# A change to a kernel

A Trainium2 kernel in raw Bass. Each change is traced through the code before it is run; then its result is given, and at the end why.

## The inputs

From the reference program:

~~~python
D_MODEL = 1024
BATCH = 1
SEQ = 256
DEPTH = 2
N_MIXERS = 2
CONV_WIDTH = 3
ATTN_GROUPS = ((128, 1), (512, 4), (2048, 16))
N_GROUPS = len(ATTN_GROUPS)
HEADS_PER_GROUP = 5
HEAD_DIM = 64
ATTN_WIDTH = N_GROUPS * HEADS_PER_GROUP * HEAD_DIM
ROPE_THETA = 10000.0
D_FF = 2816
N_EXPERTS = 8
TOP_K = 2
D_FF_EXPERT = 2816
RMS_EPS = 1e-6
N_EVEN = (DEPTH + 1) // 2
N_ODD = DEPTH // 2
CTX_LEN = 256
GRID_W = 64
N_EVEN_2 = (DEPTH + 1) // 2
N_ODD_2 = DEPTH // 2
EPS = 1e-6
ML_HEADS = 4
ML_DQK = 128
ML_DV = 128
ML_CHUNK = 64
ML_QK_W = ML_HEADS * ML_DQK
ML_W = ML_HEADS * ML_DV
ML_GATES = 4 * ML_HEADS
GLA_HEADS = 4
GLA_DK = 64
GLA_DV = 128
GLA_LR = 16
GLA_TAU = 16.0
GLA_CHUNK = 32
GLA_QK_W = GLA_HEADS * GLA_DK
GLA_W = GLA_HEADS * GLA_DV
MIX_W = ML_W + GLA_W
IN_SIZES = (ML_QK_W, ML_QK_W, ML_W, ML_W, ML_GATES, GLA_QK_W, GLA_QK_W, GLA_W, GLA_W, 2 * GLA_LR)
IN_WIDTH = sum(IN_SIZES)
RW_HEAD = 64
RW_HEADS = D_MODEL // RW_HEAD
RW_DECAY_LR = 64
RW_A_LR = 64
def setup_inputs(seed=0):
    out = dict(first_inputs(seed))
    for name, value in second_inputs(seed + 1).items():
        if name != "x":
            out[name + "_2"] = value
    return out
def setup_inputs(seed=0):
    import zlib
    import numpy as np
    out = dict(_drawn_inputs(seed))
    spreads = {}
    factors = {'ffn_conv_b_2': 6.811,
     'ev_conv_b_2': 33.261,
     'ev_gla_b_2': 4.989,
     'ev_head_g_2': 64.0,
     'rw_w1_2': 8.0,
     'rw_w2_2': 8.0,
     'rw_a0_2': 4.938,
     'rw_a1_2': 5.036,
     'rw_a2_2': 4.935}
    for name, (base, spread) in spreads.items():
        noise = np.random.default_rng([zlib.crc32(name.encode()), seed]).standard_normal(out[name].shape)
        drawn = base * np.exp(spread * noise) if base else spread * noise
        out[name] = jnp.asarray(drawn.astype(out[name].dtype))
    for name, factor in factors.items():
        out[name] = (out[name] * factor).astype(out[name].dtype)
    return out
~~~

## The kernel

This version passes the check below. Parts that the changes do not touch are left out, as marked.

~~~python
import numpy as np
import concourse.bass as bass
from concourse import mybir
F32 = mybir.dt.float32
I32 = mybir.dt.int32
U32 = mybir.dt.uint32
ALU = mybir.AluOpType
ACT = mybir.ActivationFunctionType
AX = mybir.AxisListType
P = 128
D = 1024
KD = D // P
S = 256
T = 2 * S
F = 2816
KF = F // P
# ... lines 17 to 19 left out
EPS = 1e-6
RING = 11
UT = 16
EXPERT_UNITS = (2 * KF * KD + KF * KD) // UT
LAT = slice(S, T)
CTX = slice(0, S)
GRID_W = 64
CH = 64
NB = T // P
# ... lines 29 to 34 left out
    at, out = 0, {}
# ... lines 36 to 46 left out
WIDE = 512
class Signal:
    def __init__(self, nc, name):
        self.sem = nc.alloc_semaphore(name)
        self.base = 0
    def at(self, n):
        return self.base + n
class Share:
    def __init__(self, sem, base):
        self.sem, self.base = sem, base
    def at(self, n):
        return self.base + n
class Link:
    def __init__(self, signal, eng):
        self.s, self.eng, self.n, self.turn, self.per = signal, eng, 0, None, 0
# ... lines 62 to 70 left out
    def mark(self, ins):
        ins.then_inc(self.s.sem, 1)
        self.n += 1
    def wait(self):
        self.eng.wait_ge(self.s.sem, self.value())
# ... lines 76 to 79 left out
    def close(self):
        self.s.base += self.n
class Kernel:
    def __init__(self, nc, aps):
# ... lines 84 to 86 left out
        self.X = sb("X", [P, KD, T])
        self.H = sb("H", [P, KD, T])
        self.W = sb("W", [P, 16384])
# ... lines 90 to 94 left out
        self.sm = sb("sm", [P, 512])
        self.ps = nc.alloc_psum_tensor("ps", [P, 8, 512], F32)
        c = lambda i, n=1: self.const[:, i * P:(i + n) * P]
        self.ident, self.ones, self.prot = c(0), c(1), c(2)
# ... lines 99 to 101 left out
        self.spread = sb("spread", [P, 744])
        self.hat = sb("hat", [P, 4, P])
# ... lines 104 to 106 left out
        self.unit = 0
        sig = lambda n: Signal(nc, n)
        self.mm = sig("matmul_done")
# ... lines 110 to 115 left out
        self.dvel = sig("dve_order")
# ... lines 117 to 127 left out
    def shared(self, name, n):
        if name not in self.by_name:
            self.by_name[name] = Signal(self.nc, name)
        s = self.by_name[name]
        s.base += n
        return Share(s.sem, s.base - n)
    def v(self, name, i=0, n=1):
        s = VEC[name].start + i
        return self.vec[:, s:s + n]
    def slot(self, u):
# ... lines 138 to 145 stand in the diff
            order += [(1, v), (1, v + 1)]
# ... lines 147 to 156 stand in the diff
            if kind == 0 and 1 <= u < seven:
                self.product[u] = n
# ... lines 159 to 161 left out
            tiles = range(u * UT, min(u * UT + UT, len(owner))) if kind == 0 else ()
# ... lines 163 to 171 left out
        self.total = n
    def at(self, u):
        return self.place[0, u]
# ... lines 175 to 179 left out
def plan(owner):
# ... lines 181 to 193 left out
def gemm(k, pe, n_out, kt, rhs, out, before, signals, first=0, turn=None, rounds=0, plan=None, ada=None, ready=None,
         abreast=1, shared_bank=False, more=None):
    at_first = [o * kt + kk for kk in range(kt) for o in range(abreast)]
    for i in [first + t for t in at_first] + list(range(first + abreast * kt, first + n_out * kt)):
        o, kk = divmod(i - first, kt)
        u, p = divmod(i, UT)
        at = u if plan is None else plan.at(u)
# ... lines 201 to 209 left out
        mm = pe.matmul(out(o), lhsT=k.ring[:, k.slot(at), p * P:(p + 1) * P], rhs=rhs(kk),
                       start=kk == 0 and not (shared_bank and o % 2), stop=kk == kt - 1, skip_group_check=shared_bank)
# ... lines 212 to 216 left out
class Modulation:
    def __init__(self, k, groups, c, width, bank, done=None):
        self.k, self.groups, self.c, self.width, self.bank = k, groups, c, width, bank
        self.done = done or k.mm
        self.units = groups * KD // 4
        self.at = 7 if width == 1 else 22
        part = self.at + 32
        first = 0 if width == 1 else 312
        self.spread = k.spread[:, first:first + KD * part].rearrange("p (k n) -> p k n", k=KD)
# ... lines 226 to 239 left out
class Several:
    def __init__(self, *each):
        self.each = each
        self.units = sum(m.units for m in each)
        self.done = each[0].done if each else None
    def unit(self, pe, place, v):
        for m in self.each:
            if v < m.units:
                return m.unit(pe, place, v)
            v -= m.units
class Filling:
    def __init__(self, k, ada, place):
        self.k, self.ada, self.place, self.given = k, ada, place, 0
        self.done, self.base = ada.done, ada.done.base
        self.done.base += ada.units
# ... lines 255 to 258 left out
    def refill(self, sp, first=0, n=None):
# ... lines 260 to 264 left out
    def wait(self, eng, n=None):
        eng.wait_ge(self.done.sem, self.base + (self.ada.units if n is None else n))
# ... lines 267 to 273 left out
            def unit(u):
                sp.dma_start(k.ring[:, u, :], k.a["weights"][u]).then_inc(k.w_in[u], 16)
            sp.dma_start(k.vec[:, :], k.a["vectors"]).then_inc(vec_in.sem, 16)
            unit(0)
            sp.dma_start(k.X[:, :, LAT], k.a["tokens"][:, :, LAT]).then_inc(k.dma.sem, 16)
# ... lines 279 to 314 left out
    def __init__(self, k, ada, rows, tail):
        self.k, self.ada, self.rows, self.tail = k, ada, rows, tail
        self.copied, self.turned, self.taken = (k.shared("modulation_" + n, 1) for n in ("copied", "turned", "taken"))
        self.n = ada.width * ada.groups
    def scalar(self, act):
        act.activation(self.rows, self.k.ps[:, self.ada.bank, :], ACT.Copy).then_inc(self.copied.sem, 1)
# ... lines 321 to 329 left out
    def vector(self, dve):
        k = self.k
        link = Link(k.dvel, dve)
        dve.wait_ge(self.turned.sem, self.turned.at(1))
        self.tail(dve, link, k.ps[:, 5, 0:4 * self.n].rearrange("p (s o h) -> p o s h", s=4, h=self.ada.width))
        link.close()
        dve.sem_inc(self.taken.sem, 1)
# ... lines 337 to 347 left out
def finish1(k, ada, i, rows, late=None):
# ... lines 349 to 353 left out
        own = min(ada.groups, 6)
# ... lines 355 to 371 left out
def ada1(k, bank, groups=6, done=None):
    return Modulation(k, groups, 0, 1, bank, done)
def ada2(k, bank, done=None):
    return Modulation(k, 12, 8, 2, bank, done)
class Rms:
    COLUMNS, SPREAD = 4, 5
    def __init__(self, k, name, blocks, at, squares=KD):
        self.k, self.blocks = k, blocks
        self.squares = k.shared(f"{name}_squares", squares)
        self.sums, self.mean, self.root, self.inverse, self.spread = (
            k.shared(f"{name}_{n}", 1) for n in ("sums", "mean", "root", "inverse", "spread"))
        self.own = slice(min(blocks), max(blocks) + 1)
        self.r = k.sm[:, at:at + NB]
        self.first = True
    def add_up(self, pe, x, blocks):
        for n, b in enumerate(blocks):
            mm = pe.matmul(self.k.ps[:, self.COLUMNS, b:b + 1], lhsT=x[:, n * P:(n + 1) * P], rhs=self.k.ones[:, 0:1],
                           start=self.first, stop=True, skip_group_check=True)
            self.first = False
        return mm
    def invert(self, dve):
        own = self.own
        dve.wait_ge(self.sums.sem, self.sums.at(1))
        dve.tensor_scalar(self.r[:, own], self.k.ps[:, self.COLUMNS, own], 1.0 / D, EPS, ALU.mult, ALU.add).then_inc(self.mean.sem, 1)
        dve.wait_ge(self.root.sem, self.root.at(1))
        dve.reciprocal(self.r[:, own], self.r[:, own]).then_inc(self.inverse.sem, 1)
        dve.wait_ge(self.spread.sem, self.spread.at(1))
    def take_root(self, act):
        act.wait_ge(self.mean.sem, self.mean.at(1))
        act.activation(self.r[:, self.own], self.r[:, self.own], ACT.Sqrt).then_inc(self.root.sem, 1)
# ... lines 402 to 407 left out
class ContextSums:
    def __init__(self, k):
        self.k = k
        self.tiles = [k.W[:, 12288 + S * i:12288 + S * (i + 1)] for i in range(KD)]
        self.squares, self.added, self.sums = (k.shared(f"context_{n}", c) for n, c in (("squares", KD), ("added", KD - 1), ("sums", 1)))
        self.kept = k.sm[:, 420:422]
    def scalar(self, act):
        for i in range(KD):
            act.activation(self.tiles[i], self.k.X[:, i, CTX], ACT.Square).then_inc(self.squares.sem, 1)
    def pool(self, pool):
        for i in range(1, KD):
# ... lines 419 to 421 left out
            pool.tensor_tensor(self.tiles[0], self.tiles[0], self.tiles[i], ALU.add).then_inc(self.added.sem, 1)
    def tensor(self, pe):
        k = self.k
        pe.wait_ge(self.added.sem, self.added.at(KD - 1))
        for b in range(2):
            mm = pe.matmul(k.ps[:, 3, b:b + 1], lhsT=self.tiles[0][:, b * P:(b + 1) * P], rhs=k.ones[:, 0:1], start=True, stop=True)
        mm.then_inc(self.sums.sem, 1)
    def vector(self, dve):
        dve.wait_ge(self.sums.sem, self.sums.at(1))
        dve.tensor_copy(self.kept, self.k.ps[:, 3, 0:2])
class Beside(Rms):
    def __init__(self, k, cols, sq, total):
        super().__init__(k, "beside", range(cols.start // P, cols.stop // P), 400)
        self.added = k.shared("beside_added", KD - 2)
        n = cols.stop - cols.start
        self.sq, self.total = [x[:, 0:n] for x in sq], total[:, 0:n]
    def square(self, act, o, src):
        if o >= 2:
            act.wait_ge(self.added.sem, self.added.at(max(1, o - 2)))
        act.activation(self.sq[o % 2], src, ACT.Square).then_inc(self.squares.sem, 1)
    def add(self, pool):
        for o in range(1, KD - 1):
            pool.wait_ge(self.squares.sem, self.squares.at(o + 1))
            if o > 1:
                pool.wait_ge(self.added.sem, self.added.at(o - 1))
            pool.tensor_tensor(self.total, self.sq[0] if o == 1 else self.total, self.sq[o % 2], ALU.add)\
                .then_inc(self.added.sem, 1)
    def add_tiles(self, pe):
        pe.wait_ge(self.added.sem, self.added.at(KD - 2))
# ... lines 451 to 456 stand in the diff
        self.halves = [(h, c) for h, c in enumerate((CTX, LAT)) if c.start >= cols.start and c.stop <= cols.stop]
        self.normed, self.h = k.shared("normed", KD), k.shared("input_ready", KD)
    def tensor(self, pe):
        self.rms.add_tiles(pe)
        self.rms.to_all(pe)
    def vector(self, dve):
        k, cols = self.k, self.cols
        self.rms.invert(dve)
        for i in range(KD):
            dve.tensor_tensor(k.H[:, i, cols], k.X[:, i, cols], k.ps[:, Rms.SPREAD, cols], ALU.mult).then_inc(self.normed.sem, 1)
    def scalar(self, act):
        k = self.k
        self.rms.take_root(act)
        for i in range(KD):
            act.wait_ge(self.normed.sem, self.normed.at(i + 1))
            for h, c in self.halves:
                ins = act.activation(k.H[:, i, c], k.H[:, i, c], ACT.Identity, scale=self.scale(i, h), bias=self.shift(i, h))
            ins.then_inc(self.h.sem, 1)
# ... lines 475 to 518 stand in the diff
        self.g, self.pairs = g, pairs
        self.paired, self.first_spread, self.changed = k.shared("paired", 1), k.shared("first_spread", 1), k.shared("changed", KD)
        self.before = k.sm[:, 400:404]
        self.six, self.context, self.part = k.sm[:, 402:408], k.sm[:, 420:422], k.sm[:, 416:418]
        self.sums_of_x = k.sm[:, 408:412]
    def tensor(self, pe):
        k, rms = self.k, self.rms
        pe.wait_ge(self.paired.sem, self.paired.at(1))
        rms.add_up(pe, self.pairs[0], rms.blocks)
        pe.wait_ge(rms.squares.sem, rms.squares.at(2 * KD))
        rms.add_up(pe, self.pairs[KD - 1], rms.blocks).then_inc(rms.sums.sem, 1)
# ... lines 530 to 534 left out
    def vector(self, dve):
        k, rms, part = self.k, self.rms, self.part
        columns = k.ps[:, Rms.COLUMNS, :]
        link = Link(k.dvel, dve)
        dve.tensor_scalar(rms.r[:, 0:2], self.context, 1.0 / D, EPS, ALU.mult, ALU.add)
        total = self.pairs[0]
        for i in range(1, KD - 1):
            dve.wait_ge(rms.squares.sem, rms.squares.at(2 * i + 2))
# ... lines 543 to 553 left out
        spread = k.ps[:, Rms.SPREAD, :]
# ... lines 555 to 568 left out
        k, rms = self.k, self.rms
# ... lines 570 to 582 left out
def parts2(k, layer, which):
    m, v = k.mod2, 3 * which
    return lambda t, h: m[:, layer, (v + 1) * 8 + t, h:h + 1], lambda t, h: m[:, layer, v * 8 + t, h:h + 1]
class Gate:
    def __init__(self, k, layer, which, cols):
        self.k, self.layer, self.which, self.cols = k, layer, which, cols
        self.g = k.sm[:, 0:16].rearrange("p (t h) -> p t h", h=2)
        self.known = k.shared("gate_known", 1)
        self.halves = [(h, c) for h, c in enumerate((CTX, LAT)) if c.start >= cols.start and c.stop <= cols.stop]
    def vector(self, dve):
        v = 3 * self.which + 2
        dve.tensor_tensor(self.g, self.k.mod2[:, self.layer, v * 8:v * 8 + 8, :],
                          self.k.v("norm_g2", self.layer * 32 + (2 * self.which + 1) * 8, 8).unsqueeze(2).to_broadcast([P, 8, 2]),
                          ALU.mult).then_inc(self.known.sem, 1)
    def out(self, act, Y, o, src):
        act.wait_ge(self.known.sem, self.known.at(1))
        for h, c in self.halves:
            own = slice(c.start - self.cols.start, c.stop - self.cols.start)
# ... lines 601 to 630 left out
    n_out, h, units = 24, S // 2, 12
# ... lines 632 to 634 left out
    unit_done, out_done, signals, total = p.unit_done, p.out_done, p.signals, p.total
    done = {("C21", 0): 8, ("C12", 0): 8, ("first", 0): 2}
    for n, name in enumerate(("S1", "S3", "S2", "S4")):
        done[name, 1] = n + 1
    for n, name in enumerate(("T1", "T3", "T2", "T4")):
        done[name, 0] = n + 5
# ... lines 641 to 647 left out
    seven = Seven(k, p, k.H[:, :, LAT], S, (n_out + 8) * S, done)
    seven.top = lambda u: Z[:, CONV_ORDER[2 * u], h:S]
    seven.bottom = lambda u: Z[:, CONV_ORDER[2 * u + 1], :]
# ... lines 651 to 654 left out
            sp.dma_start(k.X[:, :, CTX], k.a["tokens"][:, :, CTX]).then_inc(k.dma.sem, 16)
# ... lines 656 to 664 left out
                pe.wait_ge(k.act.sem, k.act.at(done["first", u - 1]))
# ... lines 666 to 692 left out
                dve.wait_ge(k.act.sem, k.act.at(done["first", u]))
# ... lines 694 to 723 left out
def stage_out_residual(k, x, gate, rms, finishes, context=None):
    nc = k.nc
    unit_done, out_done, signals, total = plan([i // KD for i in range(8 * KD)])
# ... lines 727 to 767 left out
        self.k, self.plan, self.h, self.done = k, plan, n // 2, done
        h = self.h
        self.B = lambda a, b: B[:, 4 * a - 4:4 * a, h * b - h:h * b]
        free = [at]
# ... lines 772 to 774 left out
        self.T = [None] + [take(4 * h).rearrange("p (k t) -> p k t", k=4) for _ in range(4)]
        self.S = [take(4 * WIDE).rearrange("p (s n) -> p s n", s=4) for _ in range(2)]
        self.x1, self.u2, self.u3, self.c12 = ([take(h), take(h)] for _ in range(4))
        self.up = [take(n), take(n)]
# ... lines 779 to 788 left out
        k, S, T, B, done = self.k, self.S[u % 2], self.T, self.B, self.done
        A = self.quarter(u)
        place = self.plan.at(u)
# ... lines 792 to 796 left out
        after = lambda name, u: pe.wait_ge(k.dve.sem, k.dve.at(done[name, u]))
# ... lines 798 to 816 left out
        k, T, B, done = self.k, self.T, self.B, self.done
# ... lines 818 to 824 left out
        k, S, done = self.k, self.S[u % 2], self.done
        A = self.quarter(u)
        place = self.plan.at(u)
# ... lines 828 to 837 left out
        k, done, h = self.k, self.done, self.h
# ... lines 839 to 856 left out
    owner = [t // KD for t in range(2 * KF * KD)] + [2 * KF + t // KF for t in range(KD * KF)]
    p = Plan(owner, ada.units, seven=KF)
    unit_done, out_done, signals, total = p.unit_done, p.out_done, p.signals, p.total
# ... lines 860 to 862 left out
    done = {("A", 0): 9}
    for n, name in enumerate(("S1", "S3", "S2", "S4")):
        done[name, 1] = n + 1
    for n, name in enumerate(("T1", "T3", "T2", "T4")):
        done[name, 0] = n + 5
# ... lines 868 to 880 left out
    seven = Seven(k, p, k.H[:, :, LAT], S, 7680, done)
# ... lines 882 to 891 left out
                pe.wait_ge(k.act.sem, k.act.at(done["first", u - 1]))
# ... lines 893 to 939 left out
                    dve.wait_ge(k.act.sem, k.act.at(done["first", u]))
# ... lines 941 to 968 left out
def stage_attention(k, pre, ada):
    nc = k.nc
    W = k.W
# ... lines 972 to 981 left out
    owner = [t // KD for t in range(16 * KD)] + [16 + u for u in range(4) for _ in range(UT)]
# ... lines 983 to 1198 left out
class Moe:
    def __init__(self, k):
        W = k.W
# ... lines 1202 to 1347 left out
class Slot:
    def __init__(self, k, moe, turn, mm, act, dve, weights, landed):
# ... lines 1350 to 1352 left out
        W = k.W
# ... lines 1354 to 1659 left out
class SecondSlots:
    def __init__(self, k, moe, gate, unit0):
        self.k, self.moe, self.gate, self.unit0 = k, moe, gate, unit0
        self.uses = [len(range(s, EXPERT_UNITS, 4)) for s in range(4)]
        self.side = k.W[:, 8192:16384].rearrange("p (s n) -> p s n", s=4)
# ... lines 1665 to 1688 left out
    def scalar(self, act):
        self.turns(act, lambda t: self.slot(t).scalar(act))
    def vector(self, dve):
        self.turns(dve, lambda t: self.slot(t).vector(
            dve, dve.value_load(self.moe.over[0:1, bass.ds(t, 1)], min_val=0, max_val=2 * NE - 1), self.gate))
def stage_square(k, cols, Y, gate, rms):
    nc = k.nc
    n = cols.stop - cols.start
    unit_done, out_done, signals, total = plan([i // KD for i in range(8 * KD)])
    with nc.Block() as block:
# ... lines 1699 to 1702 left out
        def _(pe):
            def before(o):
# ... lines 1705 to 1713 stand in the diff
        @block.scalar
        def _(act):
            for o in range(8):
                act.wait_ge(k.mm.sem, k.mm.at(out_done[o]))
                rms.square(act, o, k.ps[:, o % 4, 0:n])
                gate.out(act, Y, o, k.ps[:, o % 4, 0:n]).then_inc(k.act.sem, 1)
# ... lines 1720 to 1733 stand in the diff
    rows = S // GRID_W
    gate = Gate(k, layer, 1, cols)
    def up(dve, f):
        dve.wait_ge(k.mm.sem, k.mm.at(out_done[2 * f + 1]))
        dve.wait_ge(k.act.sem, k.act.at(f + 1))
        dve.tensor_tensor(A[:, f, :], k.ps[:, (2 * f + 1) % 4, 0:n], conv[:, f % 2, 0:n],
                          ALU.mult).then_inc(k.dve.sem, 1)
    with nc.Block() as block:
# ... lines 1742 to 1745 left out
        def _(pe):
            pre.tensor(pe)
            def before(o):
                if o >= 4:
# ... lines 1750 to 1756 stand in the diff
                    pe.wait_ge(k.act.sem, k.act.at(KF + o - 3))
                if o == 7 and finish:
# ... lines 1759 to 1764 stand in the diff
            gate.vector(dve)
            link = Link(k.dvel, dve)
            for f in range(KF):
                y, x = conv[:, f % 2, 0:n], k.ps[:, (2 * f) % 4, 0:n]
                w = lambda a, b: k.v("fcw", layer * 9 * KF + (3 * a + b) * KF + f)
                dve.wait_ge(k.mm.sem, k.mm.at(out_done[2 * f]))
# ... lines 1771 to 1789 left out
                    else:
                        ins.then_inc(k.dve.sem, 1)
# ... lines 1792 to 1797 stand in the diff
        @block.gpsimd
        def _(pool):
# ... lines 1800 to 1802 left out
        def _(act):
# ... lines 1804 to 1807 left out
            for o in range(8):
                act.wait_ge(k.mm.sem, k.mm.at(out_done[down0 + o]))
# ... lines 1810 to 1812 left out
                gate.out(act, Y, o, k.ps[:, o % 4, 0:n]).then_inc(k.act.sem, 1)
                if o == 5 and finish:
                    act.wait_ge(k.mm.sem, k.mm.at(unit_done[p.place[1, ada.units - 1]]))
# ... lines 1816 to 1824 left out
class Even:
    def __init__(self, k):
        W = k.W
# ... lines 1828 to 1839 left out
        free = lambda i: W[:, 10240 + i * T:10240 + (i + 1) * T]
        self.rows, self.w2, self.I, self.F, self.e, self.B = (self.gate[:, i, :] for i in range(6))
        self.L = [[free(0), free(1)], [free(2), free(3)]]
def stage_even_project(k, ev, pre, slots):
    nc = k.nc
    n_out = 21
    owner = [i // KD for i in range(n_out * KD)]
    unit_done, out_done, signals, total = plan(owner)
# ... lines 1848 to 1857 left out
    with nc.Block() as block:
# ... lines 1859 to 1865 left out
        def _(pe):
# ... lines 1867 to 1873 left out
            def before(o):
# ... lines 1875 to 1914 left out
        def _(dve):
# ... lines 1916 to 1951 left out
            def decays(j):
                one = k.ones[:, 0:1]
                for z in range(2):
                    L, C = ev.L[j][z], ev.C[j][z]
# ... lines 1956 to 2059 left out
def stage_even_mix(k, ev, done):
# ... lines 2061 to 2087 left out
    with nc.Block() as block:
# ... lines 2089 to 2228 left out
        def _(act):
            def decay(n):
                j, l, z = steps[n]
                C, E, D = ev.C[j][z], mx.E[n % 2], mx.D[n % 2]
# ... lines 2233 to 2298 left out
            def scale(i):
                act.wait_ge(sem["rstd"], 1 if i < EARLY else 2)
                for t in range(NB):
                    y = ev.qk[:, order[i], block_at(t)]
                    ins = act.activation(y, y, ACT.Copy, scale=ev.rstd[:, 4 * i + t:4 * i + t + 1])
                ins.then_inc(sem["scaled_act"], 1)
# ... lines 2305 to 2359 left out
            def scale(i):
                pool.wait_ge(sem["rstd"], 1 if i < EARLY else 2)
                y = ev.qk[:, order[i], :].rearrange("p (b d) -> p b d", b=NB)
                pool.tensor_tensor(y, y, ev.rstd[:, 4 * i:4 * i + 4].unsqueeze(2).to_broadcast([P, NB, P]),
                                   ALU.mult).then_inc(sem["scaled_pool"], 1)
# ... lines 2365 to 2370 left out
        def _(dve):
# ... lines 2372 to 2423 left out
            def normalise(u):
                h, z = divmod(u, 2)
                dve.wait_ge(sem["av"], u + 1)
                both = ps[:, 2:4, 0:258].rearrange("p a (t c) -> p a t c", t=2)
# ... lines 2428 to 2448 left out
            def inverse(i):
# ... lines 2450 to 2488 left out
def halves_of(x):
    return [x[:, 0:T], x[:, T:2 * T]]
def block2_even(k, slots):
    both = slice(0, T)
    ev = Even(k)
    first = AfterFirst(k, *parts2(k, 0, 0), [k.W[:, T * i:T * (i + 1)] for i in range(KD)], lambda t: k.v("final_g", t))
    done = stage_even_project(k, ev, first, slots)
# ... lines 2496 to 2508 stand in the diff
    XX = k.W[:, 0:4096].rearrange("p (o t) -> p o t", o=KD)
    XB = [k.W[:, 4096 * (b + 1):4096 * (b + 2)].rearrange("p (o t) -> p o t", o=KD) for b in range(2)]
    out = k.W[:, 12288:14336].rearrange("p (o t) -> p o t", o=4)
    owner = [i // KD for i in range(27 * KD)]
    unit_done, out_done, signals, total = plan(owner)
# ... lines 2514 to 2519 stand in the diff
        def _(sp):
            refill(k, sp, unit_done, 14, ahead=14)
        @block.tensor
        def _(pe):
            pre.tensor(pe)
            for n in range(6):
                first_o = 0 if n == 0 else last[n - 1] + 1
# ... lines 2527 to 2540 stand in the diff
                if quarter % 2 == 0:
                    pieces = [(x[:, 1:S], h[:, 0:S - 1])]
# ... lines 2543 to 2547 left out
                dve.wait_ge(turned.sem, turned.at(i + 1))
                for n, (a, b) in enumerate(pieces):
                    dve.tensor_tensor(a, a, b, ALU.add).then_inc(shifted.sem, 1)
            def mixed(n, i):
# ... lines 2552 to 2566 stand in the diff
                for i in range(KD):
                    mixed(n, i)
        @block.gpsimd
        def _(pool):
# ... lines 2571 to 2583 stand in the diff
                act.wait_ge(k.mm.sem, k.mm.at(out_done[o]))
                act.activation(k.X[:, 2 * (o - 24):2 * (o - 24) + 2, CTX],
                               k.ps[:, o % 4, :].rearrange("p (a t) -> p a t", a=2), f).then_inc(k.act.sem, 1)
            act.wait_ge(k.mm.sem, k.mm.at(out_done[26]))
            act.activation(k.X[:, 5, CTX], k.ps[:, 2, LAT], ACT.Sigmoid).then_inc(k.act.sem, 1)
# ... lines 2589 to 2594 left out
class Scan:
    TILES = 8
    SA, U, Y = (3, 4), (5, 6), 7
    def __init__(self, k):
# ... lines 2599 to 2607 left out
        blocks = lambda x: x.rearrange("p (n t) -> p n t", t=CH)
# ... lines 2609 to 2654 left out
def stage_rwkv(k):
# ... lines 2656 to 2658 left out
    E = float(np.exp(-0.5))
# ... lines 2660 to 2702 left out
            def place(z, i):
                c = sc.chunk(z, i)
                return c, c // 2, half(c % 2)
# ... lines 2706 to 3148 left out
def block2_rwkv(k, pre):
    stage_rwkv_project(k, pre)
# ... lines 3151 to 3161 stand in the diff
    first, second, third, fourth = ada1(k, 6, 4), ada1(k, 6, 8), ada1(k, 6), ada1(k, 7, done=k.between)
    fifth = ada2(k, 6, done=k.between)
    beside = lambda at: Beside(k, LAT, halves_of(k.W[:, at:at + 2 * T]), k.W[:, at + 2 * T:at + 3 * T])
# ... lines 3165 to 3168 left out
    finish = finish1(k, second, 1, k.W[:, 0:WIDE], late=0)
# ... lines 3170 to 3185 left out
def tiles(w):
    kk, n = w.shape
    kp, np_ = -(-kk // P) * P, -(-n // P) * P
    if (kp, np_) != (kk, n):
        w = np.pad(w, ((0, kp - kk), (0, np_ - n)))
    return w.reshape(kp // P, P, np_ // P, P).transpose(2, 0, 1, 3)
# ... lines 3192 to 3200 left out
    w = np.pad(w, ((0, 0), (0, np_ - n)))
    return w.reshape(KD, P, np_ // 256, 256).transpose(2, 1, 0, 3).reshape(-1, P, KD * 256)
def wide_units(w):
    n = w.shape[1]
    return w.reshape(2, 4, P, n // WIDE, WIDE).transpose(3, 0, 2, 1, 4).reshape(-1, P, 4 * WIDE)
def woven(own, *more):
    more = np.concatenate(more)
    return np.stack([more[u] if kind else own[u] for kind, u in weave(len(own), len(more))])
def cols(v):
    return np.ascontiguousarray(v).reshape(-1, P).T
def swiglu_units(g, u, d):
    gu = np.stack([tiles(g), tiles(u)], axis=1).reshape(-1, P, P)
    return units(np.concatenate([gu, tiles(d).reshape(-1, P, P)]))
# ... lines 3214 to 3226 left out
def layout(i):
# ... lines 3228 to 3234 left out
    for g in range(NE // 4):
        e = slice(4 * g, 4 * g + 4)
        up = np.stack([i["moe_w_gate"][0, e], i["moe_w_up"][0, e]], axis=2)
        up = up.reshape(4, 2, 4, P, 2, F // S, S).transpose(5, 1, 0, 3, 2, 4, 6)
# ... lines 3239 to 3259 left out
    rows, bias = np.zeros((D, P), np.float32), np.zeros((P, 1), np.float32)
    bg = i["ev_b_gates_2"][0]
    for z in range(2):
        rows[:, 32 * z:32 * z + 16] = glr[:, 16 * z:16 * z + 16]
        for n, at in enumerate((64 + 32 * z, 80 + 32 * z)):
            c = slice(8 * z + 4 * n, 8 * z + 4 * n + 4)
            rows[:, at:at + 4], bias[at:at + 4, 0] = mg[:, c], bg[c]
    up = lambda l: np.split(i["ffn_w_up_2"][l], 2, axis=1)
    parts += [units(tiles(np.concatenate([rows, mq, mk, gq, gk, mo, gg], axis=1))),
              moving(np.concatenate([mv, gv], axis=1)),
              units(tiles(i["ev_w_out_2"][0])),
              woven(swiglu_units(*up(0), i["ffn_w_down_2"][0]), wide_units(i["w_mod_2"][1]))]
    h64 = lambda w: np.pad(w, ((0, 0), (0, 64)))
    parts += [units(tiles(np.concatenate([i["rw_w_rkv_2"][0, 0], i["rw_w_rkv_2"][0, 1], i["rw_w_rkv_2"][0, 2],
                                          i["rw_w1_2"][0, 0], i["rw_w1_2"][0, 1], h64(i["rw_a1_2"][0]),
                                          i["rw_g1_2"][0]], axis=1))),
              units(tiles(i["rw_w_o_2"][0])),
              swiglu_units(*up(1), i["ffn_w_down_2"][1])]
# ... lines 3278 to 3317 left out
def kernel(**inputs):
# ... lines 3319 to 3323 left out
    aps = {n: nc.dram_tensor(n, a.shape, mybir.dt.from_np(a.dtype), kind="ExternalInput").ap() for n, a in arrays.items()}
    aps["out"] = nc.dram_tensor("out", (P, KD, S), F32, kind="ExternalOutput").ap()
# ... lines 3326 to 3329 left out
~~~

## The check

Each version is built for the chip and then run in the instruction-level simulator with its race detector on. The run must end, and the outputs must be finite and agree with the reference within bounds. A version can fail by a data race, a semaphore race, a deadlock, NaN or inf, wrong values, a read of memory that it has not written, or a refusal by the build. The simulator fills memory that was never written with NaN and refuses most reads of bytes that still belong to an earlier tile.

## Change 1, to the kernel above

~~~diff
--- before.py
+++ after.py
@@ -138,8 +138,8 @@
         return (self.unit + u) % RING
     def landed(self, u):
         return 16 * ((self.unit + u) // RING + 1)
-def weave(units, more):
-    order, v = [], 0
+def weave(units, more, early=0):
+    order, v = [(1, i) for i in range(early)], early
     for u in range(units):
         order.append((0, u))
         while v + 2 <= min(more, more * (u + 1) // (units - 2 if units > 2 * KD else units)):
@@ -147,10 +147,10 @@
             v += 2
     return order + [(1, i) for i in range(v, more)]
 class Plan:
-    def __init__(self, owner, more=0, seven=0):
+    def __init__(self, owner, more=0, seven=0, early=0):
         self.product = {}
         self.units = -(-len(owner) // UT)
-        self.order = weave(self.units, more)
+        self.order = weave(self.units, more, early)
         self.place = {x: i for i, x in enumerate(self.order)}
         self.unit_done, self.out_done, self.signals, n = [], {}, set(), 0
         for kind, u in self.order:
@@ -451,6 +451,53 @@
         self.add_up(pe, self.total, self.blocks)
         pe.wait_ge(self.squares.sem, self.squares.at(KD))
         self.add_up(pe, self.sq[1], self.blocks).then_inc(self.sums.sem, 1)
+class Ahead(Beside):
+    SUMS = 7
+    def __init__(self, k, cols, sq, total, xy, yy):
+        super().__init__(k, cols, sq, total)
+        n = cols.stop - cols.start
+        self.cols, self.n = cols, n
+        self.crossed, self.cross_sums = k.shared("crossed", 4), k.shared("cross_sums", 1)
+        self.xy, self.yy = [x[:, 0:n] for x in xy], [x[:, 0:n] for x in yy]
+        self.first_cross = True
+    def cross(self, dve, link, o, Y):
+        y = Y[:, o, 0:self.n]
+        at = 2 if o == 0 else o % 2
+        for t, x in ((self.xy, self.k.X[:, o, self.cols]), (self.yy, y)):
+            ins = dve.tensor_tensor(t[at], x, y, ALU.mult)
+            if o == KD - 1:
+                ins.then_inc(self.crossed.sem, 1)
+            else:
+                link.mark(ins)
+        if 1 <= o < KD - 1:
+            link.wait()
+            for t in (self.xy, self.yy):
+                ins = dve.tensor_tensor(t[2], t[2], t[at], ALU.add)
+                if o == KD - 2:
+                    ins.then_inc(self.crossed.sem, 1)
+                else:
+                    link.mark(ins)
+        if o < KD - 2:
+            link.wait()
+    def cross_up(self, pe, x, at):
+        for n, b in enumerate(self.blocks):
+            mm = pe.matmul(self.k.ps[:, self.SUMS, at + b:at + b + 1], lhsT=x[:, n * P:(n + 1) * P], rhs=self.k.ones[:, 0:1],
+                           start=self.first_cross, stop=True, skip_group_check=True)
+            self.first_cross = False
+        return mm
+    def add_totals(self, pe):
+        pe.wait_ge(self.added.sem, self.added.at(KD - 2))
+        self.add_up(pe, self.total, self.blocks)
+        pe.wait_ge(self.crossed.sem, self.crossed.at(2))
+        self.cross_up(pe, self.xy[2], 0)
+        self.cross_up(pe, self.yy[2], NB)
+    def add_last(self, pe):
+        pe.wait_ge(self.squares.sem, self.squares.at(KD))
+        self.add_up(pe, self.sq[1], self.blocks).then_inc(self.sums.sem, 1)
+        pe.wait_ge(self.crossed.sem, self.crossed.at(3))
+        self.cross_up(pe, self.xy[1], 0)
+        pe.wait_ge(self.crossed.sem, self.crossed.at(4))
+        self.cross_up(pe, self.yy[1], NB).then_inc(self.cross_sums.sem, 1)
 class Norm:
     def __init__(self, k, cols, scale, shift, rms):
         self.k, self.cols, self.scale, self.shift, self.rms = k, cols, scale, shift, rms
@@ -475,44 +522,67 @@
     def ready(self, eng, i):
         eng.wait_ge(self.h.sem, self.h.at(i + 1))
 class AfterY(Norm):
-    def __init__(self, k, cols, scale, shift, before, sq, Y):
-        super().__init__(k, cols, scale, shift, Rms(k, "after", range(cols.start // P, cols.stop // P), 404))
+    def __init__(self, k, cols, scale, shift, before, Y):
+        super().__init__(k, cols, scale, shift, Rms(k, "after", range(cols.start // P, cols.stop // P), 404, squares=0))
+        self.rms.SPREAD = 7
         self.before, self.Y, self.n = before, Y, cols.stop - cols.start
-        self.sq = [x[:, 0:self.n] for x in sq]
-        self.part, self.changed, self.summed = k.shared("part", KD), k.shared("changed", KD // 2), k.shared("summed", KD - 1)
-        self.odd = k.shared("odd_changed", KD // 2)
+        self.part, self.changed, self.odd = k.shared("part", KD), k.shared("changed", KD // 2), k.shared("odd_changed", KD // 2)
+        self.sums_of_x, self.tail = k.sm[:, 408:412], k.sm[:, 412:416]
     def tensor(self, pe):
-        self.before.add_tiles(pe)
+        self.before.add_last(pe)
         self.before.to_all(pe)
-        for i in range(KD):
-            pe.wait_ge(self.rms.squares.sem, self.rms.squares.at(i + 1))
-            mm = self.rms.add_up(pe, self.sq[i % 2], self.rms.blocks)
-            mm.then_inc(self.rms.sums.sem if i == KD - 1 else self.summed.sem, 1)
         self.rms.to_all(pe)
-    def vector(self, dve):
-        k, cols, Y = self.k, self.cols, self.Y
-        self.before.invert(dve)
-        for i in range(KD + 1):
+    def vector(self, dve, then=lambda i: None, later=0):
+        k, cols, Y, before, rms = self.k, self.cols, self.Y, self.before, self.rms
+        own = rms.own
+        link = Link(k.dvel, dve)
+        before.cross(dve, link, KD - 1, Y)
+        dve.wait_ge(before.sums.sem, before.sums.at(1))
+        dve.tensor_scalar(before.r[:, own], k.ps[:, Rms.COLUMNS, own], 1.0 / D, EPS, ALU.mult, ALU.add).then_inc(before.mean.sem, 1)
+        dve.wait_ge(before.root.sem, before.root.at(1))
+        dve.reciprocal(before.r[:, own], before.r[:, own]).then_inc(before.inverse.sem, 1)
+        dve.wait_ge(before.inverse.sem, before.inverse.at(1))
+        dve.wait_ge(before.cross_sums.sem, before.cross_sums.at(1))
+        x, tail, r = self.sums_of_x[:, own], self.tail[:, own], before.r[:, own]
+        both = k.ps[:, Ahead.SUMS, 0:2 * NB].rearrange("p (s b) -> p s b", s=2)
+        link(dve.tensor_tensor(tail, both[:, 1, own], r, ALU.mult))
+        link(dve.scalar_tensor_tensor(tail, both[:, 0, own], 2.0, tail, ALU.mult, ALU.add))
+        link(dve.tensor_tensor(tail, tail, r, ALU.mult))
+        link(dve.tensor_tensor(x, x, tail, ALU.add))
+        dve.tensor_scalar(rms.r[:, own], x, 1.0 / D, EPS, ALU.mult, ALU.add).then_inc(rms.mean.sem, 1)
+        dve.wait_ge(rms.root.sem, rms.root.at(1))
+        dve.reciprocal(rms.r[:, own], rms.r[:, own]).then_inc(rms.inverse.sem, 1)
+        dve.wait_ge(before.spread.sem, before.spread.at(1))
+        for i in range(KD + 2 + later):
             if i < KD:
                 dve.tensor_tensor(Y[:, i, 0:self.n], Y[:, i, 0:self.n], k.ps[:, Rms.SPREAD, cols], ALU.mult).then_inc(self.part.sem, 1)
-            if i % 2:
+            if i % 2 and i < KD:
                 dve.wait_ge(self.part.sem, self.part.at(i))
                 dve.tensor_tensor(k.X[:, i - 1, cols], k.X[:, i - 1, cols], Y[:, i - 1, 0:self.n], ALU.add).then_inc(self.changed.sem, 1)
-        super().vector(dve)
+            j = i - 2
+            if 0 <= j < KD:
+                done = self.odd if j % 2 else self.changed
+                dve.wait_ge(done.sem, done.at(j // 2 + 1))
+                if j == 0:
+                    dve.wait_ge(rms.spread.sem, rms.spread.at(1))
+                dve.tensor_tensor(k.H[:, j, cols], k.X[:, j, cols], k.ps[:, rms.SPREAD, cols], ALU.mult).then_inc(self.normed.sem, 1)
+            then(j)
+        link.close()
     def pool(self, pool):
         k, cols = self.k, self.cols
         for i in range(1, KD, 2):
             pool.wait_ge(self.part.sem, self.part.at(i + 1))
             pool.tensor_tensor(k.X[:, i, cols], k.X[:, i, cols], self.Y[:, i, 0:self.n], ALU.add).then_inc(self.odd.sem, 1)
-    def scalar(self, act):
+    def scalar(self, act, then=lambda i: None):
+        k = self.k
         self.before.take_root(act)
+        self.rms.take_root(act)
         for i in range(KD):
-            done = self.odd if i % 2 else self.changed
-            act.wait_ge(done.sem, done.at(i // 2 + 1))
-            if i >= 2:
-                act.wait_ge(self.summed.sem, self.summed.at(i - 1))
-            act.activation(self.sq[i % 2], self.k.X[:, i, self.cols], ACT.Square).then_inc(self.rms.squares.sem, 1)
-        super().scalar(act)
+            act.wait_ge(self.normed.sem, self.normed.at(i + 1))
+            for h, c in self.halves:
+                ins = act.activation(k.H[:, i, c], k.H[:, i, c], ACT.Identity, scale=self.scale(i, h), bias=self.shift(i, h))
+            ins.then_inc(self.h.sem, 1)
+            then(i)
 class AfterFirst(Norm):
     def __init__(self, k, scale, shift, pairs, g):
         super().__init__(k, slice(0, T), scale, shift, Rms(k, "after", range(NB), 404, squares=2 * KD))
@@ -1705,9 +1775,15 @@
                 if o >= 4:
                     pe.wait_ge(k.act.sem, k.act.at(o - 3))
             gemm(k, pe, 8, KD, lambda kk: k.H[:, kk, cols], lambda o: k.ps[:, o % 4, 0:n], before, signals)
+            rms.add_totals(pe)
         @block.vector
         def _(dve):
             gate.vector(dve)
+            link = Link(k.dvel, dve)
+            for o in range(KD - 1):
+                dve.wait_ge(k.act.sem, k.act.at(o + 1))
+                rms.cross(dve, link, o, Y)
+            link.close()
         @block.gpsimd
         def _(pool):
             rms.add(pool)
@@ -1720,14 +1796,14 @@
     k.mm.base += total
     k.act.base += 8
     k.unit += U_SQ
-def stage_conv_ffn(k, layer, cols, Y, ada, pre, rms, finish=None):
+def stage_conv_ffn(k, layer, cols, Y, ada, pre, rms, finish=None, ahead=True):
     nc = k.nc
     n = cols.stop - cols.start
     both = n == T
     A = k.W[:, 0:KF * n].rearrange("p (o t) -> p o t", o=KF)
     conv = k.W[:, 15360:15360 + 2 * T].rearrange("p (b t) -> p b t", b=2)
     owner = [t // KD for t in range(2 * KF * KD)] + [2 * KF + t // KF for t in range(KD * KF)]
-    p = Plan(owner, ada.units)
+    p = Plan(owner, ada.units, early=min(KD, ada.units))
     unit_done, out_done, signals, total = p.unit_done, p.out_done, p.signals, p.total
     down0 = 2 * KF
     lat0 = n - S
@@ -1750,7 +1826,8 @@
                     f = o // 2 - 2
                     pe.wait_ge(k.dve.sem, k.dve.at(conv_done(f) if o % 2 == 0 else up_done(f)))
             gemm(k, pe, down0, KD, lambda kk: k.H[:, kk, cols], lambda o: k.ps[:, o % 4, 0:n], before, signals,
-                 plan=p, ada=ada, ready=pre.ready)
+                 plan=p, ada=ada, ready=pre.ready, abreast=2,
+                 more=(lambda kk: ada.unit(pe, p.place[1, kk], kk)) if ada.units else None)
             def before_down(o):
                 pe.wait_ge(k.dve.sem, k.dve.at(down0))
                 if o >= 4:
@@ -1759,6 +1836,8 @@
                     finish.tensor(pe)
             gemm(k, pe, 8, KF, lambda kk: A[:, kk, :], lambda o: k.ps[:, o % 4, 0:n], before_down,
                  signals, first=down0 * KD, plan=p, ada=ada)
+            if ahead:
+                rms.add_totals(pe)
         @block.vector
         def _(dve):
             pre.vector(dve)
@@ -1792,6 +1871,9 @@
                 if f > 0:
                     up(dve, f - 1)
             up(dve, KF - 1)
+            for o in range(KD - 1 if ahead else 0):
+                dve.wait_ge(k.act.sem, k.act.at(KF + o + 1))
+                rms.cross(dve, link, o, Y)
             link.close()
             if finish:
                 finish.vector(dve)
@@ -2496,13 +2578,16 @@
     stage_even_mix(k, ev, done)
     Y = k.W[:, 11264:15360].rearrange("p (o t) -> p o t", o=KD)
     free = halves_of(k.W[:, 15360:16384])
-    rms = Beside(k, both, halves_of(k.W[:, 0:2 * T]), k.W[:, 2 * T:3 * T])
+    tiles = lambda x: ([x(i) for i in range(3)], [x(i) for i in range(3, 6)])
+    beside_square = tiles(lambda i: k.W[:, (3 + i) * T:(4 + i) * T])
+    rms = Ahead(k, both, halves_of(k.W[:, 0:2 * T]), k.W[:, 2 * T:3 * T], *beside_square)
     stage_square(k, both, Y, Gate(k, 0, 0, both), rms)
     ada = ada2(k, 6)
-    pre = AfterY(k, both, *parts2(k, 0, 1), rms, free, Y)
-    rms = Beside(k, both, free, k.hat[:, :, :].rearrange("p a b -> p (a b)"))
+    pre = AfterY(k, both, *parts2(k, 0, 1), rms, Y)
+    beside_ffn = tiles(lambda i: k.H[:, 1 + i, :])
+    rms = Ahead(k, both, free, k.hat[:, :, :].rearrange("p a b -> p (a b)"), *beside_ffn)
     stage_conv_ffn(k, 0, both, Y, ada, pre, rms, finish2(k, ada, 1, k.H[:, 0, :]))
-    return AfterY(k, both, *parts2(k, 1, 0), rms, free, Y)
+    return AfterY(k, both, *parts2(k, 1, 0), rms, Y)
 RW_ORDER = (0, 2, 3, 1, 4, 5)
 def stage_rwkv_project(k, pre):
     nc = k.nc
@@ -2514,6 +2599,7 @@
     last = [7, 15, 23, 24, 25, 26]
     tokens = lambda n: LAT if n in (0, 5) else slice(0, T)
     rows = S // GRID_W
+    place = lambda o: k.ps[:, o // 2, (o % 2) * S:(o % 2) * S + S]
     turned, shifted = k.shared("turned", KD), k.shared("shifted", 2 * KD)
     with nc.Block() as block:
         @block.sync
@@ -2527,14 +2613,15 @@
                 def before(o, n=n, first_o=first_o):
                     if n:
                         pe.wait_ge(k.dve.sem, k.dve.at(8 * n + 8))
-                    if first_o + o >= 4:
                         pe.wait_ge(k.act.sem, k.act.at(first_o + o - 3))
+                if n == 0:
+                    gemm(k, pe, KD, KD, lambda kk: XB[0][:, kk, LAT], place, before, signals, abreast=KD, shared_bank=True,
+                         ready=lambda eng, kk: eng.wait_ge(k.dve.sem, k.dve.at(kk + 1)))
+                    continue
                 gemm(k, pe, last[n] - first_o + 1, KD, lambda kk, n=n: XB[n % 2][:, kk, tokens(n)],
-                     lambda o, n=n, f=first_o: k.ps[:, (f + o) % 4, tokens(n)], before, signals, first=first_o * KD,
-                     ready=(lambda eng, kk: eng.wait_ge(k.dve.sem, k.dve.at(kk + 1))) if n == 0 else None)
+                     lambda o, n=n, f=first_o: k.ps[:, (f + o) % 4, tokens(n)], before, signals, first=first_o * KD)
         @block.vector
         def _(dve):
-            pre.vector(dve)
             def shift(i):
                 quarter = i // 2
                 x, h = XX[:, i, :], k.H[:, i, :]
@@ -2552,15 +2639,13 @@
                 c = tokens(n)
                 dve.scalar_tensor_tensor(XB[n % 2][:, i, c], XX[:, i, c], k.v("mu", RW_ORDER[n] * 8 + i), k.H[:, i, c],
                                          ALU.mult, ALU.add).then_inc(k.dve.sem, 1)
-            for i in range(KD + 2):
-                if i < KD:
-                    pre.ready(dve, i)
-                    dve.tensor_scalar(XX[:, i, :], k.H[:, i, :], -1.0, None, ALU.mult).then_inc(turned.sem, 1)
-                if 1 <= i <= KD:
-                    shift(i - 1)
-                if i >= 2:
-                    dve.wait_ge(shifted.sem, shifted.at(2 * (i - 2) + 2))
-                    mixed(0, i - 2)
+            def then(j):
+                if 1 <= j <= KD:
+                    shift(j - 1)
+                if 2 <= j <= KD + 1:
+                    dve.wait_ge(shifted.sem, shifted.at(2 * (j - 2) + 2))
+                    mixed(0, j - 2)
+            pre.vector(dve, then, later=2)
             for n in range(1, 6):
                 if n >= 2:
                     dve.wait_ge(k.mm.sem, k.mm.at(out_done[last[n - 2]]))
@@ -2571,13 +2656,16 @@
             pre.pool(pool)
         @block.scalar
         def _(act):
-            pre.scalar(act)
+            def then(i):
+                pre.ready(act, i)
+                act.activation(XX[:, i, :], k.H[:, i, :], ACT.Copy, scale=-1.0).then_inc(turned.sem, 1)
+            pre.scalar(act, then)
             for o in range(24):
                 act.wait_ge(k.mm.sem, k.mm.at(out_done[o]))
                 if o >= 4:
                     act.wait_ge(k.stored[o % 4], 16 * (o // 4))
                 c = tokens(o // 8)
-                act.activation(out[:, o % 4, c], k.ps[:, o % 4, c], ACT.Copy).then_inc(k.act.sem, 1)
+                act.activation(out[:, o % 4, c], place(o) if o < KD else k.ps[:, o % 4, c], ACT.Copy).then_inc(k.act.sem, 1)
                 act.wait_ge(k.act.sem, k.act.at(o + 1))
                 act.dma_start(k.a["rkv"][o % 8, :, o // 8, c], out[:, o % 4, c]).then_inc(k.stored[o % 4], 16)
             for o, f in ((24, ACT.Tanh), (25, ACT.Copy)):
@@ -3151,11 +3239,13 @@
     stage_rwkv(k)
     Y = k.W[:, 11264:15360].rearrange("p (o t) -> p o t", o=KD)
     free = halves_of(k.W[:, 15360:16384])
-    rms = Beside(k, LAT, halves_of(k.W[:, 0:2 * T]), k.W[:, 2 * T:3 * T])
+    tiles = lambda x: ([x(i) for i in range(3)], [x(i) for i in range(3, 6)])
+    beside_square = tiles(lambda i: k.W[:, (3 + i) * T:(4 + i) * T])
+    rms = Ahead(k, LAT, halves_of(k.W[:, 0:2 * T]), k.W[:, 2 * T:3 * T], *beside_square)
     stage_square(k, LAT, Y, Gate(k, 1, 0, LAT), rms)
-    pre = AfterY(k, LAT, *parts2(k, 1, 1), rms, free, Y)
+    pre = AfterY(k, LAT, *parts2(k, 1, 1), rms, Y)
     rms = Beside(k, LAT, free, k.hat[:, :, :].rearrange("p a b -> p (a b)"))
-    stage_conv_ffn(k, 1, LAT, Y, Several(), pre, rms)
+    stage_conv_ffn(k, 1, LAT, Y, Several(), pre, rms, ahead=False)
     stage_last(k, Y, rms)
 def block1(k):
     gate = lambda i: (lambda o: k.mod1[:, i, 16 + o:17 + o])
~~~

### Trace

1. The diff, in order.
   - `weave` and `Plan` gain `early`: that many `(1, i)` entries are put first in the unit order.
   - `Ahead` is new. It makes x·y and y·y tiles on DVE, with sums in PSUM bank 7 columns 0-7 and semaphores `crossed` and `cross_sums`.
   - `AfterY` drops its squares and `summed`. It uses `sums_of_x` (sm 408:412) and `tail` (sm 412:416), its spread moves to bank 7, and `then` callbacks are added.
   - `stage_square` gets crosses on DVE and `add_totals` on PE.
   - `stage_conv_ffn` gets `early=min(KD, ada.units)`, `abreast=2`, `more`, crosses and `ahead`.
   - `block2_even` gets tiles in W 1536:4608 and in H[1..6].
   - The rwkv projection packs eight products into banks 0-3, ACT negates H into XX, and shift/mix moves into `then`.
   - `block2_rwkv` gets the same W tiles and `ahead=False`.

2. `Ahead.cross`, by hand.
   - o=0 has at=2: both products go to tile 2, are marked, and are waited on.
   - o=1 writes tile 1, waits, then adds it into tile 2 and waits.
   - o=6 writes tile 0, waits, then adds it into tile 2 with two `crossed` increments. That meets `crossed.at(2)`.
   - o=7 writes tile 1, last read at o=5 and waited on there. Its increments reach 3 and 4, matching `add_last`. `shared("crossed", 4)` agrees.
   - Each DVE read-after-write has its wait, which the Trainium skill's VectorE page asks for even on one engine.

3. Can the cross tiles be overwritten while in use?
   - In the square stage they sit in W 1536:4608, beyond sq and total (0:1536) and below Y (11264). In the next block A covers them, but DVE has passed `before.cross_sums` before any A write.
   - In the FFN they lie in H[1..6]. The first cross waits for `k.act.at(KF + 1)`, a down output, hence after all up matmuls. H[0] belongs to `finish2`. Apart from the o=7 cross tiles, the next `AfterY` writes H only after `cross_sums`.
   - Both placements hold.

4. Banks 4 and 7.
   - `cross_up` starts once. Later columns find clear bits and overwrite, then `add_last` accumulates. The skill's PSUM page describes exactly that idiom for disjoint columns.
   - `rms.to_all` must write bank 7 only after DVE has read the sums. DVE reads them in `both[...]` before it increments `rms.inverse`. The body of `to_all` is left out, so whether it follows the instance's SPREAD is not visible.

5. The algebra: Σ(x+ry)² = Σx² + r(2Σxy + rΣyy).
   - The lines give tail = Σyy·r, then 2Σxy + tail, then ·r, then x += tail. That is correct.
   - `sums_of_x` has a matching name and slice in `AfterFirst`, whose writing lines are left out.
   - The rwkv stage overwrites X only in CTX, while the later `AfterY` uses LAT with own = 2:4. The carried sum stays valid there.

6. The rwkv `then` chain.
   - ACT writes XX[i] after `pre.ready(act, i)`. `shift(j-1)` waits for `turned.at(j)`.
   - With later=2 the DVE loop reaches j = 9, so shift covers 0..7 and mixed(0, ·) covers 0..7.
   - ACT reaches its output copies only after its eight `then` calls. XB[0] (4096:8192) is clear of Y. `out` (12288:14336) overlaps Y, but its writes follow the first products, which need all mixes and therefore all of Y's use.

7. Eight products abreast.
   - o=0 starts bank 0, and o=1 has start=False on bits just cleared. Accumulation is right.
   - For the n=1 gemm, o=8 (bank 0) needs act 5, o=10 (bank 2, held by products 4 and 5) needs 7, and o=11 (bank 3) needs 8. Those suffice.
   - A doubt remains. After product 0's signal, ACT copies bank 0 columns 0:256 while product 1's last matmul may still be writing columns 256:512 of bank 0. The skill calls this a collision whatever the columns. The left-out signalling lines in `plan` decide whether `out_done[0]` precedes it, and whether the detector flags disjoint columns is not shown. It is a possible failure, dependent on timing.

8. `more` in the FFN gemm. Does the signal order match the plan?
   - The plan has places 0..7 as modulation units, with counts 1..8, then products 0 and 1 at 9 and 10.
   - If `more(7)` were issued after product 0's last tile, count 8 would arrive before unit 7 is consumed. The call's position lies in lines 201-216, left out, so this stays undecided.

9. Does the weight stream in DRAM follow the new order?
   - The kernel side is `Plan(owner, ada.units, early=min(KD, ada.units))`. `ada2` has groups 12, so units = 12·8//4 = 24 and early = 8.
   - The owner list has 2·22·8 + 8·22 = 528 tiles, hence 33 units. `self.order` becomes (1,0)…(1,7), (0,0), …, and (0,0) is at place 8.
   - The host side is `woven(own, *more)`: `for kind, u in weave(len(own), len(more))`. The diff leaves it alone, so early is 0 and the packed order begins (0,0).

10. Following place 0 to the end.
   - The host puts `swiglu_units` 0 at the stream's first position: `woven(swiglu_units(*up(0), ...), wide_units(i["w_mod_2"][1]))`. Its length is the same 33 + 24, so no shape or index check notices.
   - The kernel's `at = plan.at(u)` makes the first up matmul take place 8. By the host order with early=0, u=0 gives a limit of 24·1//31 = 0. u=1 gives 1, and v+2 ≤ 1 fails. u=2 gives 72//31 = 2, so (1,0) and (1,1) follow (0,2). u=3 gives 3, none. u=4 gives 3, none. u=5 gives 4, so (1,2) and (1,3) follow.
   - The host order is thus (0,0), (0,1), (0,2), (1,0), (1,1), (0,3), (0,4), (0,5), (1,2)… Place 8 holds modulation unit 2, read as FFN tiles for products 0 and 1. `ada.unit` for v=0 reads place 0, which holds FFN weights.
   - Both are [P, 2048] fp32 data, finite and wrong. The FFN output and layer 1's modulation are corrupted, and RMS norms keep the values finite. `setup_inputs` scales no factor to zero, so the error reaches the output.

11. The layer-1 FFN passes `Several()` with 0 units, so early = 0 and `more` is None. Its packing is plain `swiglu_units`, so only layer 0 is hit.

12. Weighing. The order mismatch of steps 9 and 10 is certain on every schedule and produces no synchronisation effect, since counts and sizes agree. The bank sharing of step 7 and the signal order of step 8 are possible but rest on unseen lines. The forecast is a completed run with finite wrong outputs, with a race report as the main alternative.

Verdict before the run: it gives wrong values (chance of passing: 4 in 100).

### Result

The version failed with a data race.

~~~text
PsumBankConflict: PSUM bank conflict (core 0): Activation READ(ps) and the earlier PE WRITE(ps) both use PSUM bank 0, partitions 0-31, and nothing orders them: the earlier instruction is PE instruction #5857 and engine Activation is only synchronized with PE instructions through #5856.
Prior Instruction I-14658 :  PE Matmult out=[dt.float32@ps_set+256:[[4096, 128], [1, 256]]] in=[dt.float32@W_set+7936:[[16384, 128], [1, 256]], dt.float32@ring_set+10112:[[22528, 128], [1, 128]]] start_tensor_calc=False stop_tensor_calc=True tile_size=(128, 128) tile_position=(0, 0)  update:S[matmul_done]++1
Current Instruction I-15062 : ACT Activation wait:S[matmul_done]>=483 out=[dt.float32@W_set+12544:[[16384, 128], [1, 256]]] in=[dt.float32@ps_set:[[4096, 128], [1, 256]], 0, 1, 0] func=ActivationFunctionType.Copy  update:S[act_done]++1
~~~

## Trying a fix

Step 7 named this doubt: Activation's `wait:S[matmul_done]>=483` covers PE #5856, product 0, while #5857 still writes product 1 at `ps_set+256` in bank 0. Each copy must wait for its bank's odd product. The separate fault of steps 9 and 10 is mended in `woven`.

~~~diff
--- before.py
+++ after.py
@@ -2662,5 +2662,5 @@
             pre.scalar(act, then)
             for o in range(24):
-                act.wait_ge(k.mm.sem, k.mm.at(out_done[o]))
+                act.wait_ge(k.mm.sem, k.mm.at(out_done[o | 1 if o < KD else o]))
                 if o >= 4:
                     act.wait_ge(k.stored[o % 4], 16 * (o // 4))
@@ -3294,7 +3294,7 @@
     n = w.shape[1]
     return w.reshape(2, 4, P, n // WIDE, WIDE).transpose(3, 0, 2, 1, 4).reshape(-1, P, 4 * WIDE)
-def woven(own, *more):
+def woven(own, *more, early=0):
     more = np.concatenate(more)
-    return np.stack([more[u] if kind else own[u] for kind, u in weave(len(own), len(more))])
+    return np.stack([more[u] if kind else own[u] for kind, u in weave(len(own), len(more), early)])
 def cols(v):
     return np.ascontiguousarray(v).reshape(-1, P).T
@@ -3359,5 +3359,5 @@
               moving(np.concatenate([mv, gv], axis=1)),
               units(tiles(i["ev_w_out_2"][0])),
-              woven(swiglu_units(*up(0), i["ffn_w_down_2"][0]), wide_units(i["w_mod_2"][1]))]
+              woven(swiglu_units(*up(0), i["ffn_w_down_2"][0]), wide_units(i["w_mod_2"][1]), early=KD)]
     h64 = lambda w: np.pad(w, ((0, 0), (0, 64)))
     parts += [units(tiles(np.concatenate([i["rw_w_rkv_2"][0, 0], i["rw_w_rkv_2"][0, 1], i["rw_w_rkv_2"][0, 2],
~~~

Products 0 to 7 are copied only after both halves of their bank are finished, and the first reuse of banks 0 to 3 still waits for enough copies, so no cycle arises. The host now packs 8 modulation units first, as `Plan` reads them, with 33 + 24 units unchanged. The remaining risk lies in left-out lines: how `gemm` places `more`, and where the carried `sums_of_x` is written. Both are likely sound. Chance of passing: 83 in 100.

The patched version passed the check.

The run confirms both mends together; neither was run alone, and the patched version was not run on a chip. The wait on `out_done[o | 1 if o < KD else o]` orders each copy after both products of its bank, which cures the collision. The only overlap it removes is that of an even product's copy with its partner's last matmul in the same bank, which is the fault itself. The forecast's "likely sound" for `more` and `sums_of_x` was a guess at left-out lines, and the passing run bears it out for this check.

## Why change 1 failed

The rule that decides the case is in the message and on the Trainium skill's PSUM page: two engines collide by bank and quadrant, even at disjoint columns. Before the change, products in flight had separate banks, `(f + o) % 4`. By that page a chip would be harmed where the accesses overlap: error 1004, and ACT mostly reads wrong data.

The trace in hindsight. Step 7 named the exact pair, then left it open: "The left-out signalling lines in `plan` decide whether `out_done[0]` precedes it". The printed code already made it likely, though the lines that fill `signals` are left out. `at_first` puts product 0's last tile just before product 1's, and the printed stages wait on `out_done` separately for each product, as in `out_done[2 * f]` and `out_done[2 * f + 1]`. Its second doubt, disjoint columns, is settled for the chip by the skill page that the same step cites, and for the detector by the message.

Step 7 also called the failure "dependent on timing", and step 12 then ranked the collision as only "possible"; both are wrong for this check. The detector asks for an ordering, and the failing version supplies none, so this fault is as certain as the other and is reported while the run is still going. Step 12's forecast of a completed run with wrong outputs, and the verdict drawn from it, were therefore false.

The weight order of steps 9 and 10 recounts correctly. It is a real second fault, but no run shows its wrong values: the failing version stopped at the race, and the patched version no longer has it, since `early=KD` gives 8, equal to `min(KD, 24)`.

To carry over. When a change packs several accumulation groups into one PSUM bank, check that each access by another engine is ordered, before or after, against the matmuls of every group in that bank and the same quadrants, not only its own. Treat disjoint columns as no protection.
